# A change to a kernel

A Trainium2 kernel in raw Bass. Each change is traced through the code before it is run; then its result is given, and at the end why.

## The inputs

From the reference program:

~~~python
D_MODEL = 1024
BATCH = 1
SEQ = 512
DEPTH = 2
N_EVEN = (DEPTH + 1) // 2
N_ODD = DEPTH // 2
DN_ALPHA = (2 * DEPTH) ** 0.25
DN_BETA = (8 * DEPTH) ** -0.25
LN_EPS = 1e-5
RWKV_WIDTH = D_MODEL // 2
RWKV_HEAD_DIM = 64
RWKV_HEADS = RWKV_WIDTH // RWKV_HEAD_DIM
W_LORA = 64
A_LORA = 64
G_LORA = 128
RWKV_GN_EPS = 64e-5
RWKV_COLS = 3 * RWKV_WIDTH + W_LORA + A_LORA + G_LORA
RWKV_SPLITS = [RWKV_WIDTH, 2 * RWKV_WIDTH, 3 * RWKV_WIDTH, 3 * RWKV_WIDTH + W_LORA, 3 * RWKV_WIDTH + W_LORA + A_LORA]
LRU_WIDTH = D_MODEL // 2
LRU_BLOCKS = 8
LRU_BLOCK = LRU_WIDTH // LRU_BLOCKS
LRU_C = 8.0
LRU_CONV = 4
EVEN_IN = RWKV_COLS + 2 * LRU_WIDTH
EVEN_MIX = RWKV_WIDTH + LRU_WIDTH
CONF_WIDTH = D_MODEL // 2
CONF_CONV = 31
SSM_INNER = D_MODEL
SSM_HEAD_DIM = 64
SSM_HEADS = SSM_INNER // SSM_HEAD_DIM
SSM_GROUPS = 2
SSM_HEADS_PER_GROUP = SSM_HEADS // SSM_GROUPS
SSM_STATE = 128
SSM_CONV = 4
SSM_CHUNK = 128
SSM_XBC = SSM_INNER + 2 * SSM_GROUPS * SSM_STATE
N_MEM = 256
~~~

The reference program's inputs, by name, type and shape:

~~~text
x: float32 [1, 512, 1024]
mem: float32 [1, 256, 1024]
ev_w_in: float32 [1, 1024, 2816]
ev_mu: float32 [1, 1792]
ev_w0: float32 [1, 512]
ev_w2: float32 [1, 64, 512]
ev_a0: float32 [1, 512]
ev_a2: float32 [1, 64, 512]
ev_g2: float32 [1, 128, 512]
ev_k_k: float32 [1, 512]
ev_k_a: float32 [1, 512]
ev_r_k: float32 [1, 8, 64]
ev_gn_g: float32 [1, 512]
ev_gn_b: float32 [1, 512]
ev_lru_conv_w: float32 [1, 4, 512]
ev_lru_conv_b: float32 [1, 512]
ev_lru_wa: float32 [1, 8, 64, 64]
ev_lru_ba: float32 [1, 512]
ev_lru_wx: float32 [1, 8, 64, 64]
ev_lru_bx: float32 [1, 512]
ev_lru_lam: float32 [1, 512]
ev_w_out: float32 [1, 1024, 1024]
od_w_in: float32 [1, 1024, 3600]
od_cf_conv_w: float32 [1, 31, 512]
od_cf_conv_b: float32 [1, 512]
od_cf_ln_g: float32 [1, 512]
od_cf_ln_b: float32 [1, 512]
od_ssm_conv_w: float32 [1, 4, 1536]
od_ssm_conv_b: float32 [1, 1536]
od_dt_bias: float32 [1, 16]
od_a_log: float32 [1, 16]
od_d_skip: float32 [1, 16]
od_ssm_norm_g: float32 [1, 1024]
od_w_out: float32 [1, 1536, 1024]
xa_wq: float32 [2, 1024, 1024]
xa_wk: float32 [2, 1024, 1024]
xa_wv: float32 [2, 1024, 1024]
xa_wo: float32 [2, 1024, 1024]
ffn_w1: float32 [2, 1024, 4096]
ffn_w2: float32 [2, 4096, 1024]
ln_mix_g: float32 [2, 1024]
ln_mix_b: float32 [2, 1024]
ln_mem_g: float32 [2, 1024]
ln_mem_b: float32 [2, 1024]
ln_ffn_g: float32 [2, 1024]
ln_ffn_b: float32 [2, 1024]
~~~

## The kernel

This version passes the check below. Parts that the changes do not touch are left out, as marked.

~~~python
from collections import deque
from contextlib import ExitStack
import concourse.bass as bass
from concourse import mybir
F32 = mybir.dt.float32
F32R = mybir.dt.float32r
ALU = mybir.AluOpType
ACT = mybir.ActivationFunctionType
AX_X = mybir.AxisListType.X
P = 128
T = 512
D = 1024
KD = D // P
NT = T // P
MEM = 256
HALF = 512
CHUNK = 1024
W_SLOTS = 3
PAD = 4
PW = PAD + T
ALPHA = 4.0 ** 0.25
# ... lines 22 to 25 left out
QUARTERS = 4
# ... lines 27 to 29 left out
SC = 128
NSC = T // SC
CONF_TAPS = 31
POOL_TAPS = 14
DVE_TAPS = CONF_TAPS - POOL_TAPS - 1
CP = 32
# ... lines 36 to 39 left out
PLACE1 = [(("cgate", "cval")[_i % 2], _i // 2) for _i in range(8)] + [("dtin", 0)] + [("xbc", _i) for _i in range(12)] + \
# ... lines 41 to 48 left out
FIRST = {}
_n = 0
for _name, _count in STREAM:
    FIRST[_name] = _n
# ... lines 53 to 58 stand in the diff
             ("ccw", CONF_TAPS * 4), ("ccb", 4), ("clg", 4), ("clb", 4),
             ("scw", 48), ("scb", 12), ("sng", 8), ("dsk", 8), ("lng", 48), ("lnb", 48), ("dtb", 1), ("alog", 1)]
VEC = {}
_n = 0
for _name, _count in VEC_TILES:
# ... lines 64 to 66 left out
TILES = []
for _l in range(2):
    if _l == 0:
# ... lines 70 to 75 left out
        TILES += [("rgt0", 2), ("rtw0", 2), ("rgt1", 2), ("rtw1", 2), ("rg", 4), ("rat0", 2), ("rrho0", 2), ("rat1", 2),
                  ("rrho1", 2)]
        TILES += [("rst", 4), ("ro", 4)]
# ... lines 79 to 95 stand in the diff
    for _q in range(QUARTERS):
        TILES += [(f"up{_l}_{_q}", 8), (f"down{_l}_{_q}", 8)]
    if _l == 0:
        TILES += [("lnt0_2", 8)]
BANK = {}
AFTER = {}
TILE_OWNER = []
_made = {}
# ... lines 104 to 111 stand in the diff
        BANK[_name, _i] = _b
# ... lines 113 to 122 stand in the diff
    _kind = _name.rstrip("0123456789_")
    FAMILY[_name] = _kind
    BEFORE.setdefault(_name, _seen.get(_kind, 0))
# ... lines 126 to 132 stand in the diff
MADE = {_kind: [] for _kind in GROUP.values()}
_n = 0
for _name, _i in TILE_OWNER:
# ... lines 136 to 138 left out
def build(nc, x_tok, x_feat, mem_feat, weights, vectors, lora, lru_w, ln_rows, out):
    with ExitStack() as ctx:
        base = (nc.sbuf_base + 31) // 32 * 32
        place = {"at": base}
        def sb(name, shape, dt=F32, at=None):
            size = 4
            for n in shape[1:]:
                size *= n
            if at is None:
                at = place["at"]
                place["at"] = at + (size + 31) // 32 * 32
            return nc.alloc_sbuf_tensor_at(name, shape, dt, offset=at)
# ... lines 151 to 156 left out
        act_hi = sb("act_hi", [P, 12, T], F32R)
        act_lo = sb("act_lo", [P, 12, T], F32R)
        aux_at = place["at"]
# ... lines 160 to 170 left out
        ident = sb("ident", [P, P])
        ones = sb("ones", [P, P])
# ... lines 173 to 182 left out
        identr = sb("identr", [P, P], F32R, at=eye2_at)
        causal = sb("causal", [P, NSC, SC], at=eye2_at + P * 4)
        causalr = sb("causalr", [P, T], F32R, at=eye2_at + P * 4)
        m_scan = sb("m_scan", [P, T])
        small = sb("small", [P, 256])
        lnst = sb("lnst", [P, NT, 12])
        lnmv = sb("lnmv", [P, NT, 2])
# ... lines 190 to 195 stand in the diff
        lru_at = place["at"]
        lru_sb = sb("lru_sb", [P, 8, P])
        p0 = sb("p0", [P, 22, PW], at=aux_at)
# ... lines 199 to 205 left out
        NBT = [pair("nbt0", h_at, 0), pair("nbt1", h_at, 1)]
# ... lines 207 to 220 left out
        SLOT0 = [2, 3, 0, 1, 4, 5, 6, 7]
# ... lines 222 to 239 left out
        p1 = sb("p1", [P, 29, PW], at=aux_at)
        after_p1 = (aux_at + 29 * PW * 4 + 31) // 32 * 32
        cu = sb("cu", [P, 4, CP + T], at=after_p1)
        cacc = sb("cacc", [P, 4, T], at=after_p1 + 4 * (CP + T) * 4)
        cacc2 = sb("cacc2", [P, 2, T], at=gb_at + 4096)
        sconv = sb("sconv", [P, 2, T], at=after_p1 + 4 * (CP + T) * 4 + 8192)
        cprod = sb("cprod", [P, 2, T], at=lru_at)
        sdt = sb("sdt", [16, 2, T], at=lora_at)
# ... lines 248 to 255 stand in the diff
        xdtd = sb("xdtd", [P, 2, HALF], at=h_at + 12288)
        bt = sb("bt", [P, NSC, 256], at=gb_at)
        cbt = sb("cbt", [P, 2, T], at=gb_at + 4096)
        csq = sb("csq", [P, 4, T], at=after_p1)
        mts = sb("mts", [P, 4, T], at=after_p1)
        spill = nc.dram_tensor("spill", [P, NT, D], F32).ap()
        stm = sb("stm", [P, 4, NSC, 16])
        def mt(n):
            return mts[:, n % 4]
        def xdt(c):
# ... lines 266 to 272 stand in the diff
        def S(name):
            if name not in sems:
                sems[name] = ctx.enter_context(nc.semaphore(name))
            return sems[name]
# ... lines 277 to 279 left out
        def bank(stg, i):
            return ps[BANK[stg, i]]
        def of(stg, suffix, n):
            return S(FAMILY[stg] + suffix), BEFORE[stg] + n
        def made(kind, n):
            return S("mixer_mm"), MADE[kind][n - 1]
# ... lines 286 to 336 left out
        def _(pool):
            def fill(t, value):
                pool.memset(t, value).then_inc(S("pool_step"), 1)
                fill.n += 1
                pool.wait_ge(S("pool_step"), fill.n)
# ... lines 342 to 353 left out
            pool.tensor_scalar(center[:], bdones[:], -1.0 / RD, None, ALU.mult).then_inc(S("pool_step"), 1)
            fill.n += 1
            pool.wait_ge(S("pool_step"), fill.n)
            pool.tensor_tensor(center[:], center[:], ident[:], ALU.add).then_inc(S("pool_step"), 1)
# ... lines 358 to 411 left out
            pool.wait_ge(*made("rprod", 10))
            clear(yt_(0, 2), 0)
            pool.wait_ge(*made("rprod", 20))
            clear(yt_(1, 2), 0)
            for j in range(4):
                pool.wait_ge(S("lru_out"), 2 * j + 2)
                pool.tensor_tensor(lc[:, j], lc[:, j], li[:, j], ALU.mult).then_inc(S("l_gx"), 1)
                if j in (1, 2):
                    for b in range(2):
                        pool.wait_ge(*made("rz", 4 * j - 2 + 2 * b))
                        clear(yt_(b, j + 2), 0)
            for b in range(2):
                pool.wait_ge(*made("ryt", 9 + b))
# ... lines 425 to 429 left out
            fill(m_scan[:].rearrange("p (c t) -> p c t", t=SC)[:, :, 0:1], 0.0)
            fill(causal[:], 0.0)
            sel(causal[:], ALU.is_ge, 0, [[0, NSC], [1, SC]], -1, -1e30)
# ... lines 433 to 440 stand in the diff
                    pool.tensor_tensor(cacc2[:, j % 2], cacc2[:, j % 2], cprod[:, added % 2], ALU.add)\
                        .then_inc(S("c_add"), 1)
                    pool.wait_ge(S("c_add"), added)
            pool.wait_ge(S("h_out"), 16)
            pool.wait_ge(S("s_dtee"), 1)
            for n in range(6):
                c, q = divmod(n, 2)
                pool.wait_ge(S("sxt_out"), n + 1)
                if n >= 2:
                    pool.wait_ge(*made("sst", n - 1))
                cols = slice(q * 512, q * 512 + 512)
                pool.tensor_tensor(xdtd[:, q].rearrange("p (h v) -> p h v", v=64),
                                   xdt(c)[:, cols].rearrange("p (h v) -> p h v", v=64),
                                   bc(stm[:, 2, c, 8 * q:8 * q + 8], 64), ALU.mult).then_inc(S("s_xdtd"), 1)
        @block.tensor
        def _(pe):
            def take(stg, i):
                if AFTER[stg, i]:
                    pe.wait_ge(*out_sem(*AFTER[stg, i]))
                return bank(stg, i)
            def mm3(o, whi, wlo, xhi, xlo, first, last):
# ... lines 462 to 468 stand in the diff
                    s = c % W_SLOTS
                    if k == 0:
                        banks[i] = take(*place[i]) if place else take(stg, i)
                        pe.wait_ge(S("w_split"), c + 1)
                    cols = slice(k * P, k * P + P)
                    last = mm3(banks[i][:, 0:n], w_hi[:, s, cols], w_lo[:, s, cols], xhi[:, k, 0:n], xlo[:, k, 0:n],
                               k == 0, k == KD - 1)
                    if k == KD - 1:
                        last.then_inc(S("chunk_done"), 1)
                first = 0
                if ready:
                    for k in range(KD + 1):
                        if k < KD:
                            pe.wait_ge(*ready(k))
                            piece(0, k)
                        if k:
                            piece(1, k - 1)
                    first = 2
                for i in range(first, count):
                    if i in between:
# ... lines 489 to 494 stand in the diff
                    o = [take(stg, half * tiles + t) for t in range(tiles)]
                    c0 = FIRST[stg] + half * n_half
                    def product(k, t):
                        s, kk = (c0 + k // 2) % W_SLOTS, k % 2
                        cols = slice(kk * HALF, kk * HALF + HALF)
# ... lines 500 to 503 left out
                    for i in range(n_half - together):
                        pe.wait_ge(S("w_split"), c0 + i + 1)
                        for k in (2 * i, 2 * i + 1):
                            if between and half == 0 and k in between:
                                between[k]()
                            if ready and half == 0:
                                pe.wait_ge(*ready(k))
# ... lines 511 to 514 left out
                    for t in range(tiles):
                        for k in range(kts - 2 * together, kts):
                            if ready and half == 0 and t == 0:
                                pe.wait_ge(*ready(k))
# ... lines 519 to 727 left out
            def lru():
                pe.wait_ge(S("l_conv"), 4)
                for j in range(4):
                    for m in range(2):
                        o = take("lru", 2 * j + m)
                        pe.matmul(o[:], lru_sb[:, 4 * m + j], lc[:, j], start=True, stop=True)\
                            .then_inc(S("mixer_mm"), 1)
            def even_mixer():
                def project(n):
                    feature_major(IN0[n][0], IN0[n][1], act_hi, act_lo, T,
                                  ready=(lambda k: (S("x_split"), k // 2 + 1)) if n == 0 else None)
# ... lines 739 to 760 left out
                for b in range(2):
                    pe.wait_ge(*out_sem(f"rz{b}_5", 1))
# ... lines 763 to 765 left out
                    transitions(b, 1)
                scan()
# ... lines 768 to 794 stand in the diff
            def dt_tokens():
                pe.wait_ge(S("s_acum"), 1)
                for m in range(2):
# ... lines 798 to 800 left out
                    last.then_inc(S("mixer_mm"), 1)
            def dt_last():
                o = take("slast", 0)
                pe.wait_ge(*out_sem("stok", 2))
                pe.matmul(o[:, 0:64], lastrow[:], stm[:, 1].rearrange("p c h -> p (c h)"), start=True, stop=True)\
                    .then_inc(S("mixer_mm"), 1)
            def values_to_tokens(c):
                pe.wait_ge(S("s_conv"), 8)
                for q in range(2):
                    o = take("sxt", 2 * c + q)
                    for j in range(4):
                        last = pe.transpose(o[:, j * P:j * P + P],
                                            p1[:, XS + 4 * q + j, PAD + c * SC:PAD + c * SC + SC], ident[:])
                    last.then_inc(S("mixer_mm"), 1)
            def keys_to_tokens():
                pe.wait_ge(S("s_conv"), 12)
                for q in range(2):
# ... lines 818 to 823 left out
                    last.then_inc(S("mixer_mm"), 1)
                for g in range(2):
                    o = take("scb", g)
                    for c in range(NSC):
                        cols = slice(PAD + c * SC, PAD + c * SC + SC)
                        last = pe.matmul(o[:, c * SC:c * SC + SC], p1[:, BS + g, cols], p1[:, CS + g, cols],
                                         start=True, stop=True)
                    last.then_inc(S("mixer_mm"), 1)
            def chunk_states(c):
                pe.wait_ge(*out_sem("sbt", c // 2 + 1))
                for g in range(2):
                    pe.wait_ge(S("s_xdtd"), 2 * c + g + 1)
                    o = take("sst", 2 * c + g)
                    pe.matmul(o[:], bt[:, c, g * P:g * P + P], xdtd[:, g], start=True, stop=True)\
                        .then_inc(S("mixer_mm"), 1)
            def from_states(c):
                for g in range(2):
                    pe.wait_ge(*out_sem("sst", 2 * c - 2 + g + 1))
                    o = take("yoff", 2 * c - 2 + g)
                    pe.matmul(o[:], p1[:, CS + g, PAD + c * SC:PAD + c * SC + SC], prev[:, c - 1, g * HALF:g * HALF + HALF],
                              start=True, stop=True).then_inc(S("mixer_mm"), 1)
            def channel_mean():
                o = take("cmean", 0)
                for j in range(4):
# ... lines 848 to 875 stand in the diff
                        pe.wait_ge(S("s_mt"), hd + 1)
                        for c in range(NSC):
                            rows = slice(64 * q, 64 * q + 64)
                            cols = slice(c * SC, c * SC + SC)
                            pe.matmul(o[rows, cols], xdt(c)[:, hd * 64:hd * 64 + 64], mt(hd)[:, cols],
                                      start=(c == 0), stop=False, skip_group_check=True)
                    pe.wait_ge(S("yoff_out"), 4 + hp // 4 + 1)
                    for c in range(1, NSC):
# ... lines 884 to 891 stand in the diff
                n = 3 * l + which
                for t in range(NT):
# ... lines 894 to 902 left out
            def attention(l):
# ... lines 904 to 912 left out
                for hp in range(2):
                    for t in range(NT):
                        o = take(f"s{l}", 4 * hp + t)
                        tok = slice(t * P, t * P + P)
                        for q in range(2):
                            hd = 2 * hp + q
# ... lines 919 to 946 left out
            def mlp(l):
                for q in range(QUARTERS):
                    feature_major(f"up{l}_{q}", 8, act_hi, act_lo, T,
                                  ready=(lambda k: of(f"lnt{l}_1", "_out", k + 1)) if q == 0 else None)
                    token_major(f"down{l}_{q}", NT, KD, aux_hi, aux_lo,
                                ready=lambda k, q=q: of(f"up{l}_{q}", "_lo", k + 1), by_token=q == QUARTERS - 1)
            for l in range(2):
                if l == 0:
# ... lines 955 to 969 stand in the diff
                if l == 0:
                    to_features(0, 2)
        @block.scalar
        def _(act):
            n_split = [0]
            n_step = [0]
            def step(ins):
                n_step[0] += 1
                ins.then_inc(S("act_step"), 1)
                act.wait_ge(S("act_step"), n_step[0])
            counts = {"in_out": 14}
            def done(ins, name):
                counts[name] = counts.get(name, 0) + 1
                ins.then_inc(S(name), 1)
                act.wait_ge(S(name), counts[name])
            def split(upto):
                while n_split[0] < min(upto, N_CHUNKS):
                    c = n_split[0]
                    s = c % W_SLOTS
                    act.wait_ge(landed[s], 16 * (c // W_SLOTS + 1))
                    if c >= W_SLOTS:
                        act.wait_ge(S("chunk_done"), c - W_SLOTS + 1)
                    act.activation(w_hi[:, s], w_raw[:, s], ACT.Copy).then_inc(S("w_hi_done"), 1)
                    n_split[0] += 1
# ... lines 994 to 1244 left out
            def conf_product(n):
                j, k = divmod(n, POOL_TAPS)
                src = cu[:, j, CP - (CONF_TAPS - 1) + k:CP - (CONF_TAPS - 1) + k + T]
                added = (POOL_TAPS - 1) * j + k
                if k == 0:
                    act.wait_ge(S("cval_out"), j + 1)
                    if j >= 2:
                        act.wait_ge(S("cacc_out"), j - 1)
# ... lines 1253 to 1257 left out
            def conf_first(j):
                act.wait_ge(S("cval_out"), j + 1)
                act.wait_ge(*out_sem(*AFTER["cacc", j]))
                at = CP - (CONF_TAPS - 1) + POOL_TAPS
                done(act.activation(bank("cacc", j)[:], cu[:, j, at:at + T], ACT.Identity, bias=V("ccb", j),
                                    scale=V("ccw", 4 * POOL_TAPS + j)), "c_first")
            def ssd_first(m):
                if m >= 2:
# ... lines 1266 to 1271 stand in the diff
            for i in range(29):
                chunk("in1", i)
                stg, n = PLACE1[i]
                if stg == "cgate":
                    done(act.activation(p1[:, 4 + n, PAD:PW], bank(stg, n)[:], ACT.Sigmoid), "cgate_out")
                elif stg == "dtin":
                    done(act.activation(p1[0:16, DT, PAD:PW], bank(stg, n)[0:16], ACT.Identity,
                                        bias=vec[0:16, VEC["dtb"]:VEC["dtb"] + 1]), "dtin_out")
# ... lines 1280 to 1290 left out
                if i == 8:
                    raw = p1[0:16, DT, PAD:PW]
                    step(act.activation(sdt[:, 0], raw, ACT.Abs))
# ... lines 1294 to 1375 stand in the diff
                if i == 7:
                    memory(1)
            attention(1)
            mlp(1)
        @block.vector
        def _(dve):
            n_split = [0]
            n_step = [0]
            def step(ins, lag=0):
                n_step[0] += 1
                ins.then_inc(S("dve_step"), 1)
                if n_step[0] > lag:
                    dve.wait_ge(S("dve_step"), n_step[0] - lag)
            counts = {}
            def done(ins, name):
                counts[name] = counts.get(name, 0) + 1
                ins.then_inc(S(name), 1)
                dve.wait_ge(S(name), counts[name])
            def f(ap):
                return ap.bitcast(F32)
            def split(upto):
                while n_split[0] < min(upto, N_CHUNKS):
                    c = n_split[0]
                    s = c % W_SLOTS
                    dve.wait_ge(S("w_hi_done"), c + 1)
                    dve.tensor_tensor(w_lo[:, s], w_raw[:, s], f(w_hi[:, s]), ALU.subtract).then_inc(S("w_split"), 1)
                    n_split[0] += 1
# ... lines 1403 to 1408 left out
            def tt(o, a, b_, op):
                return dve.tensor_tensor(o, a, b_, op)
            def stt(o, a, s, b_, op0, op1):
                return dve.scalar_tensor_tensor(out=o, in0=a, scalar=s, in1=b_, op0=op0, op1=op1)
            MUL, ADD, SUB = ALU.mult, ALU.add, ALU.subtract
# ... lines 1414 to 1805 left out
            def conf_sum(j):
                dve.wait_ge(S("c_add"), (POOL_TAPS - 1) * (j + 1))
                done(tt(cacc[:, j], bank("cacc", j)[:], cacc2[:, j % 2], ADD), "cacc_out")
            def ssd_conv(m):
                x_, d_ = bank("xbc", m), sconv[:, m % 2]
                dve.wait_ge(S("s_first"), m + 1)
                for k in range(1, 4):
                    ins = stt(d_[:, k:T], x_[:, 0:T - k], V("scw", 12 * (3 - k) + m), d_[:, k:T], MUL, ADD)
                    if k < 3:
                        step(ins)
# ... lines 1816 to 1823 stand in the diff
                for q in range(2):
                    dve.wait_ge(*made("sxt", 2 * c + q + 1))
                    done(tt(by_head(xdt(c)[:, q * HALF:q * HALF + HALF]), by_head(bank("sxt", 2 * c + q)[:]),
                            bc(stm[:, 0, c, 8 * q:8 * q + 8], 64), MUL), "sxt_out")
            def next_state(c):
                for g in range(2):
                    dve.wait_ge(*out_sem("sst", 2 * c - 2 + g + 1))
                    cols = slice(g * HALF, g * HALF + HALF)
                    nxt = by_head(prev[:, c, cols])
                    step(tt(nxt, by_head(prev[:, c - 1, cols]), bc(stm[:, 3, c, 8 * g:8 * g + 8], 64), MUL))
                    dve.wait_ge(*made("sst", 2 * c + g + 1))
                    done(tt(nxt, nxt, by_head(bank("sst", 2 * c + g)[:]), ADD), "sst_out")
            def grown(c):
                dve.wait_ge(S("h_out"), 16)
                for g in range(2):
                    dve.wait_ge(*made("yoff", 2 * c - 2 + g + 1))
# ... lines 1840 to 1843 left out
            for i in range(29):
# ... lines 1845 to 1848 left out
                if 2 <= i < 10 and i % 2 == 0:
                    j = i // 2 - 1
                    dve.wait_ge(S("cgate_out"), j + 1)
                    dve.wait_ge(S("chunk_done"), FIRST["in1"] + i)
                    done(tt(cu[:, j, CP:CP + T], bank("cval", j)[:], p1[:, 4 + j, PAD:PW], MUL), "cval_out")
                if 10 <= i < 22:
# ... lines 1855 to 1904 stand in the diff
                    done(tt(mt(n), mt(n), cbt[:, hp // 4], MUL), "s_mt")
            def rstd(g):
                dve.wait_ge(S("rsum_out"), g + 1)
                root = small[:, RROOT + 4 * g:RROOT + 4 * g + 4]
                done(dve.reciprocal(root, root), "r_rstd")
            def rms(g):
                dve.wait_ge(*made("rbc", g + 1))
                for j in range(4):
                    z_ = p1[:, ZS + 4 * g + j, PAD:PW]
                    done(stt(z_, z_, V("sng", 4 * g + j), bank(f"rbc{g}", 0)[:], MUL, MUL), "mix_f1")
# ... lines 1915 to 1923 stand in the diff
                dve.wait_ge(*made("sy", hp + 1))
                xs, z_ = p1[:, XS + hp, PAD:PW], p1[:, ZS + hp, PAD:PW]
                done(stt(xs, xs, V("dsk", hp), bank(f"sy{hp}", 0)[:], MUL, ADD), "sy_out")
                dve.wait_ge(S("zin_out"), hp + 1)
# ... lines 1928 to 1941 stand in the diff
            for half in range(2):
                for i in range(6):
# ... lines 1944 to 1983 left out
    def tiles(v):
        v = v.reshape(-1, v.shape[-1])
        return v.reshape(v.shape[0] * v.shape[1] // P, P).T
# ... lines 1987 to 1997 left out
    lru = _np.zeros((P, 8, P), _np.float32)
# ... lines 1999 to 2021 left out
~~~

## The check

Each version is built for the chip and then run in the instruction-level simulator with its race detector on. The run must end, and the outputs must be finite and agree with the reference within bounds. A version can fail by a data race, a semaphore race, a deadlock, NaN or inf, wrong values, a read of memory that it has not written, or a refusal by the build. The simulator fills memory that was never written with NaN and refuses most reads of bytes that still belong to an earlier tile.

## Change 1, to the kernel above

~~~diff
--- before.py
+++ after.py
@@ -53,6 +53,9 @@
     _n += _count
 N_CHUNKS = _n
 SOURCE = list(range(N_CHUNKS))
+for _half in range(2):
+    _at = FIRST["out1"] + 6 * _half
+    SOURCE[_at:_at + 6] = [_at + _i for _i in (2, 3, 0, 1, 4, 5)]
 SOURCE[FIRST["in1"]:FIRST["in1"] + 8] = [FIRST["in1"] + _i for _i in (4, 0, 5, 1, 6, 2, 7, 3)]
 VEC_TILES = [("mu", 14), ("w0", 4), ("a0", 4), ("kk", 4), ("ka", 4), ("rk", 4), ("gng", 4), ("gnb", 4),
              ("lcw", 16), ("lcb", 4), ("lba", 4), ("lbx", 4), ("lam", 4),
@@ -79,17 +82,18 @@
         TILES += [("out0", 4), ("rback", 4), ("out0", 4)]
     else:
         INSERTED = {2: [("cacc", 1)], 5: [("cacc", 1)], 8: [("cacc", 1)], 14: [("cacc", 1)],
-                    12: [("free cacc", 0)], 13: [("stok", 2)], 16: [("free cacc", 1)], 18: [("slast", 1)],
+                    12: [("free cacc", 0)], 15: [("stok", 2)], 16: [("free cacc", 1)], 18: [("slast", 1)],
                     20: [("sxt", 2)], 21: [("free cacc", 2), ("sxt", 2)], 22: [("sxt", 2)], 23: [("sxt", 2)],
-                    24: [("sbt", 2), ("scb", 2)], 25: [("free cacc", 3), ("sst", 2), ("cmean", 1)],
-                    26: [("sst", 2), ("yoff", 2)], 27: [("sst", 2), ("csum", 1)], 28: [("yoff", 2), ("crb", 1), ("sbc0", 2)]}
+                    24: [("sbt", 2), ("scb", 2)], 25: [("sst", 2)], 26: [("free cacc", 3), ("sst", 2), ("cmean", 1), ("yoff", 2)],
+                    27: [("sst", 2)], 28: [("yoff", 2)]}
         for _i in range(29):
             TILES += INSERTED.get(_i, []) + [(PLACE1[_i][0], 1)]
-        TILES += [("yoff", 2)]
+        TILES += [("csum", 1), ("yoff", 2), ("sbc0", 2), ("sbc1", 2)]
         for _h in range(8):
-            TILES += [(f"sbc{_h + 1}", 2)] * (_h < 7) + [(f"sy{_h}", 1)]
-            TILES += [("rsum0", 1)] * (_h == 4) + [("rbc0", 1)] * (_h == 6)
-        TILES += [("out1", 4), ("rsum1", 1), ("rbc1", 1), ("out1", 4)]
+            TILES += [(f"sbc{_h + 2}", 2)] * (_h < 6) + [(f"sy{_h}", 1)]
+            TILES += [("crb", 1)] * (_h == 0) + [("rsum", 1)] * (_h in (1, 5)) + [("rbc0", 1)] * (_h == 6)
+            TILES += [("free rsum", 0)] * (_h == 6)
+        TILES += [("out1", 4), ("rbc1", 1), ("free rsum", 1), ("out1", 4)]
     TILES += [(f"k{_l}", 8), (f"lnt{_l}_0", 8), (f"v{_l}", 4), (f"q{_l}", 8), (f"s{_l}", 8),
               (f"pt{_l}_0", 4), (f"pt{_l}_1", 4), (f"pv{_l}_0", 4), (f"pv{_l}_1", 4), (f"wo{_l}", 8),
               (f"lnt{_l}_1", 8)]
@@ -104,8 +108,8 @@
 _free = deque(range(8))
 _last = [None] * 8
 for _name, _count in TILES:
-    if _name == "free cacc":
-        _free.append(BANK["cacc", _count])
+    if _name in ("free cacc", "free rsum"):
+        _free.append(BANK[_name[5:], _count])
         continue
     for _i in range(_made.get(_name, 0), _made.get(_name, 0) + _count):
         _b = _free.popleft()
@@ -113,10 +117,10 @@
         AFTER[_name, _i] = _last[_b]
         _last[_b] = (_name, _i + 1)
         TILE_OWNER.append((_name, _i + 1))
-        if _name != "cacc":
+        if _name not in ("cacc", "rsum"):
             _free.append(_b)
     _made[_name] = _made.get(_name, 0) + _count
-TILES = [_tile for _tile in TILES if _tile[0] != "free cacc"]
+TILES = [_tile for _tile in TILES if _tile[0] not in ("free cacc", "free rsum")]
 FAMILY, BEFORE = {}, {}
 _seen = {}
 for _name, _count in TILES:
@@ -126,7 +130,7 @@
     _seen[_kind] = _seen.get(_kind, 0) + _count
 GROUP = {"rdec": "rlora", "ra": "rlora", "rg": "rlora", "rgt": "rt", "rtw": "rt", "rat": "rt", "rrho": "rt",
          "cmean": "c", "csum": "c", "crb": "c"}
-for _name in "rss rbon rprod rtok rw lru ryt rz rback stok slast sxt sbt scb sst yoff sbc sy rsum rbc".split():
+for _name in "rss rbon rprod rtok rw lru ryt rz rback stok slast sxt sbt scb sst yoff sbc sy rbc".split():
     GROUP[_name] = _name
 RELEASED = {("rst", 1): 3, ("rst", 2): 4, ("rst", 3): 7, ("rst", 4): 7,
             ("ro", 1): 3, ("ro", 2): 4, ("ro", 3): 7, ("ro", 4): 8}
@@ -190,6 +194,7 @@
         lnsd = sb("lnsd", [P, NT])
         eps = sb("eps", [P, 1])
         omu = sb("omu", [P, 14])
+        heads16 = sb("heads16", [P, 16])
         dend = sb("dend", [P, 2, 2, NRC])
         lora_at = place["at"]
         lora_sb = sb("lora_sb", [P, 2, T])
@@ -248,8 +253,10 @@
         DT, XS, BS, CS, ZS = 8, 9, 17, 19, 21
         YT1 = [0, 1, 2, 3] + [ZS + i for i in range(8)]
         prev = sb("prev", [P, NSC - 1, D], at=aux_at)
-        acum_hi = sb("acum_hi", [16, T], F32R, at=aux_at + 12288)
-        acum_lo = sb("acum_lo", [16, T], F32R, at=aux_at + 14336)
+        from_sums = sb("from_sums", [48, T], at=aux_at + 12288)
+        to_sums = sb("to_sums", [48, T], at=aux_at + 14336)
+        head_sums = [sb("head_sums01", [48, 2, T], at=after_p1 + 4 * (CP + T) * 4 + 8192), sb("head_sums23", [48, 2, T], at=lru_at)]
+        SLOT1 = [4, 5, 6, 7, 0, 1, 2, 3, 8, 9, 10, 11]
         assert 16384 <= 8 * PW * 4
         xdts = [sb("xdt01", [P, 2, D], at=act_at + 16384), sb("xdt23", [P, 2, D], at=act_at + 40960)]
         yoff = sb("yoff", [P, NSC - 1, D], at=h_at)
@@ -266,7 +273,7 @@
             return xdts[c // 2][:, c % 2]
         def done_of(r, c):
             return small[:, r + 16 * c:r + 16 * c + 16]
-        GROWTH, NEGATED, CROOT, RROOT = 0, 64, 202, 206
+        GROWTH, CROOT, RROOT = 0, 202, 206
         assert place["at"] <= nc.sbuf_usable_end and after_p1 + 20992 <= mix_end
         ps = [ctx.enter_context(nc.psum_tensor(f"bank{i}", [P, 512], F32)) for i in range(8)]
         sems = {}
@@ -433,8 +440,15 @@
             pool.tensor_copy(causalr[:], causal[:].rearrange("p c t -> p (c t)")).then_inc(S("pool_step"), 1)
             fill.n += 1
             pool.wait_ge(S("pool_step"), fill.n)
+            pool.tensor_tensor(heads16[:], ident[:, 0:16], ident[:, 32:48], ALU.add).then_inc(S("pool_step"), 1)
+            fill.n += 1
+            pool.wait_ge(S("pool_step"), fill.n)
             pool.tensor_copy(identr[:], ident[:]).then_inc(S("masks"), 1)
             for j in range(4):
+                if j == 2:
+                    pool.wait_ge(S("cval_out"), 4)
+                    pool.memset(to_sums[:], -1.0).then_inc(S("sums_set"), 1)
+                    pool.memset(from_sums[:], 1.0).then_inc(S("sums_set"), 1)
                 for n in range(1, POOL_TAPS):
                     added = (POOL_TAPS - 1) * j + n
                     pool.wait_ge(S("c_prod"), POOL_TAPS * j + n + 1)
@@ -462,7 +476,7 @@
                 pe.matmul(o, whi, xlo, start=first, stop=False)
                 pe.matmul(o, wlo, xhi, start=False, stop=False)
                 return pe.matmul(o, whi, xhi, start=False, stop=last)
-            def feature_major(stg, count, xhi, xlo, n, ready=None, between={}, place=None):
+            def feature_major(stg, count, xhi, xlo, n, ready=None, between={}, inside={}, place=None):
                 banks = {}
                 def piece(i, k):
                     c = FIRST[stg] + i
@@ -489,6 +503,8 @@
                         between[i]()
                     for k in range(KD):
                         piece(i, k)
+                        if i in inside:
+                            inside[i](k)
             def token_major(stg, tiles, kts, xhi, xlo, ready=None, between=None, by_token=False, slot=range(12)):
                 n_half = kts // 2
                 for half in range(2):
@@ -768,27 +784,34 @@
             def decay_rows(hp):
                 for q in range(2):
                     hd = 2 * hp + q
+                    pe.wait_ge(S("s_head"), hd + 1)
                     o = take(f"sbc{hp}", q)
-                    head = identr[0:16, hd:hd + 1].to_broadcast([16, P])
-                    pe.matmul(o[:], head, acum_hi[:], start=True, stop=False)
-                    pe.matmul(o[:], head, acum_lo[:], start=False, stop=False)
-                    pe.matmul(o[:], identr[:], causalr[:], start=False, stop=True).then_inc(S("mixer_mm"), 1)
-            def token_sums(name, tiles):
-                o = take(name, 0)
+                    to_head = head_sums[hp % 2]
+                    for c in range(NSC):
+                        cols = slice(c * SC, c * SC + SC)
+                        pe.matmul(o[:, cols], from_sums[:, cols], to_head[:, q, cols], start=(c == 0), stop=False,
+                                  skip_group_check=True)
+                    pe.matmul(o[:], identr[:], causalr[:], start=False, stop=True, skip_group_check=True)\
+                        .then_inc(S("mixer_mm"), 1)
+            def token_sums(o, tile, j, first):
                 for c in range(NSC):
-                    for j in range(4):
-                        last = pe.matmul(o[:, c:c + 1], tiles(j)[:, c * SC:c * SC + SC], ones[:, 0:1], start=(j == 0),
-                                         stop=(j == 3))
-                last.then_inc(S("mixer_mm"), 1)
+                    last = pe.matmul(o[:, c:c + 1], tile[:, c * SC:c * SC + SC], ones[:, 0:1],
+                                     start=(first and c == 0), stop=(j == 3), skip_group_check=True)
+                return last
+            def square_sums(hp):
+                g, j = divmod(hp, 4)
+                if j == 0:
+                    take("rsum", g)
+                pe.wait_ge(S("s_ysq"), hp + 1)
+                last = token_sums(bank("rsum", g), p1[:, XS + hp, PAD:PW], j, j == 0)
+                if j == 3:
+                    last.then_inc(S("rsum_mm"), 1)
             def across_features(name, at):
                 o = take(name, 0)
                 for c in range(NSC):
                     last = pe.matmul(o[:, c * SC:c * SC + SC], small[:, at + c:at + c + 1].to_broadcast([P, P]), ident[:],
                                      start=True, stop=True)
                 last.then_inc(S("mixer_mm"), 1)
-            def square_sums(g):
-                pe.wait_ge(S("s_ysq"), 4 * g + 4)
-                token_sums(f"rsum{g}", lambda j: p1[:, XS + 4 * g + j, PAD:PW])
             def square_roots(g):
                 pe.wait_ge(S("r_rstd"), g + 1)
                 across_features(f"rbc{g}", RROOT + 4 * g)
@@ -848,28 +871,26 @@
                     pe.wait_ge(S("cacc_out"), j + 1)
                     last = pe.matmul(o[:], ones[:], cacc[:, j], start=(j == 0), stop=(j == 3))
                 last.then_inc(S("mixer_mm"), 1)
-            def at_25():
-                chunk_states(0)
-                channel_mean()
             def at_26():
                 chunk_states(1)
+                channel_mean()
                 from_states(1)
-            def at_27():
-                chunk_states(2)
-                pe.wait_ge(S("c_sq"), 4)
-                token_sums("csum", lambda j: csq[:, j])
-            def at_28():
-                from_states(2)
-                pe.wait_ge(S("c_rstd"), 1)
-                across_features("crb", CROOT)
-                pe.wait_ge(S("s_alo"), 1)
+            def variance(k):
+                if k % 2:
+                    if k == 1:
+                        take("csum", 0)
+                    pe.wait_ge(S("c_sq"), k // 2 + 1)
+                    last = token_sums(bank("csum", 0), csq[:, k // 2], k // 2, k == 1)
+                    if k == KD - 1:
+                        last.then_inc(S("mixer_mm"), 1)
+            def odd_mixer():
+                from_states(3)
                 pe.wait_ge(S("masks"), 2)
                 decay_rows(0)
-            def odd_mixer():
-                from_states(3)
+                decay_rows(1)
                 for hp in range(8):
-                    if hp < 7:
-                        decay_rows(hp + 1)
+                    if hp < 6:
+                        decay_rows(hp + 2)
                     o = take(f"sy{hp}", 0)
                     for q in range(2):
                         hd = 2 * hp + q
@@ -884,8 +905,11 @@
                         last = pe.matmul(o[:, c * SC:c * SC + SC], yoff[:, c - 1, hp * P:hp * P + P], ident[:],
                                          start=False, stop=(c == NSC - 1), skip_group_check=True)
                     last.then_inc(S("mixer_mm"), 1)
-                    if hp == 4:
-                        square_sums(0)
+                    if hp == 0:
+                        pe.wait_ge(S("c_rstd"), 1)
+                        across_features("crb", CROOT)
+                    if hp:
+                        square_sums(hp - 1)
                     if hp == 6:
                         square_roots(0)
             def to_features(l, which):
@@ -955,15 +979,16 @@
                     even_mixer()
                 else:
                     feature_major("in1", 29, act_hi, act_lo, T, ready=lambda k: of("lnt0_2", "_out", k + 1),
-                                  between={13: dt_tokens, 18: dt_last, 20: lambda: values_to_tokens(0),
+                                  between={15: dt_tokens, 18: dt_last, 20: lambda: values_to_tokens(0),
                                            21: lambda: values_to_tokens(1), 22: lambda: values_to_tokens(2),
-                                           23: lambda: values_to_tokens(3), 24: keys_to_tokens, 25: at_25, 26: at_26,
-                                           27: at_27, 28: at_28}, place=PLACE1)
+                                           23: lambda: values_to_tokens(3), 24: keys_to_tokens, 25: lambda: chunk_states(0),
+                                           26: at_26, 27: lambda: chunk_states(2), 28: lambda: from_states(2)},
+                                  inside={28: variance}, place=PLACE1)
                     odd_mixer()
                 token_major(f"out{l}", NT, 8 if l == 0 else 12, act_hi, act_lo,
                             ready=lambda k, l=l: (S("mix_lo"), 8 * l + k + 1),
-                            between={2: lambda: square_sums(1), 4: lambda: square_roots(1)} if l else {3: even_back},
-                            slot=range(12) if l else SLOT0)
+                            between={1: lambda: square_sums(7), 5: lambda: square_roots(1)} if l else {3: even_back},
+                            slot=SLOT1 if l else SLOT0)
                 attention(l)
                 to_features(l, 1)
                 mlp(l)
@@ -1266,6 +1291,15 @@
                     act.wait_ge(S("s_conv"), m - 1)
                 done(act.activation(sconv[:, m % 2], bank("xbc", m)[:], ACT.Identity, bias=V("scb", m),
                                     scale=V("scw", 36 + m)), "s_first")
+            def head_row(hp):
+                if hp >= 2:
+                    act.wait_ge(*made("sbc", 2 * hp - 2))
+                else:
+                    act.wait_ge(S("masks"), 2)
+                for q in range(2):
+                    hd = 2 * hp + q
+                    done(act.activation(head_sums[hp % 2][:, q], to_sums[:], ACT.Copy, scale=heads16[0:48, hd:hd + 1]),
+                         "s_head")
             def ssd_gate(m):
                 act.wait_ge(S("xbc_out"), m + 1)
                 done(act.activation(p1[:, XS + m, PAD:PW], sconv[:, m % 2], ACT.Silu), "s_conv")
@@ -1294,82 +1328,84 @@
                     step(act.activation(sdt[:, 0], sdt[:, 0], ACT.Exp, scale=-1.0))
                     step(act.activation(small[0:16, 200:201], vec[0:16, VEC["alog"]:VEC["alog"] + 1], ACT.Exp))
                     done(act.activation(sdt[:, 0], sdt[:, 0], ACT.Ln, bias=1.0), "s_sp")
-                if i == 11:
+                if i == 14:
+                    act.wait_ge(S("sums_set"), 2)
                     act.wait_ge(S("s_acum"), 1)
-                    done(act.activation(acum_hi[:], sdt[:, 1], ACT.Copy), "s_ahi")
+                    step(act.activation(to_sums[0:16], sdt[:, 1], ACT.Copy))
+                    done(act.activation(from_sums[32:48], sdt[:, 1], ACT.Copy), "s_sums")
                 if 10 <= i < 22:
                     ssd_gate(i - 10)
                 if i == 17:
                     act.wait_ge(*made("slast", 1))
                     done(act.activation(stm[:, 3], bank("slast", 0)[:, 0:64].rearrange("p (c h) -> p c h", c=NSC),
                                         ACT.Copy), "slast_out")
-                if i == 19:
-                    tokens = stm[:, 1].rearrange("p c h -> p (c h)")
+                if i == 22:
                     act.wait_ge(S("s_dte"), 1)
                     step(act.activation(stm[:, 2], stm[:, 2], ACT.Exp))
                     step(act.activation(stm[:, 3], stm[:, 3], ACT.Exp))
-                    step(act.activation(small[:, GROWTH:GROWTH + 64], tokens, ACT.Exp))
-                    done(act.activation(small[:, NEGATED:NEGATED + 64], tokens, ACT.Copy, scale=-1.0), "s_dtee")
+                    done(act.activation(small[:, GROWTH:GROWTH + 64], stm[:, 1].rearrange("p c h -> p (c h)"), ACT.Exp),
+                         "s_dtee")
                 if i == 23:
                     for q in range(2):
                         act.wait_ge(*made("sbt", q + 1))
                         done(act.activation(bt[:, 2 * q:2 * q + 2].rearrange("p c n -> p (c n)"), bank("sbt", q)[:],
                                             ACT.Copy), "sbt_out")
+                if i == 24:
                     act.wait_ge(S("cacc_out"), 4)
                     for g in range(2):
                         act.wait_ge(*made("scb", g + 1))
                         done(act.activation(cbt[:, g], bank("scb", g)[:], ACT.Copy), "scb_out")
-                if i == 24:
                     for g in range(2):
                         act.wait_ge(*made("sst", g + 1))
                         done(act.activation(prev[:, 0, g * HALF:g * HALF + HALF], bank("sst", g)[:], ACT.Copy), "sst_out")
-                if i == 25:
+                if i == 26:
                     for j in range(4):
                         act.wait_ge(S("c_cent"), j + 1)
                         done(act.activation(csq[:, j], cacc[:, j], ACT.Square), "c_sq")
-                if i == 26:
-                    act.wait_ge(*made("c", 2))
-                    done(act.activation(small[:, CROOT:CROOT + 4], bank("csum", 0)[:, 0:4], ACT.Sqrt, bias=eps[:, 0:1],
-                                        scale=1.0 / 512), "csum_out")
+                if i == 27:
+                    head_row(0)
+                    head_row(1)
             split(FIRST["out1"] + W_SLOTS)
             def decays(hp):
                 for n in (2 * hp, 2 * hp + 1):
                     act.wait_ge(*made("sbc", n + 1))
                     if hp >= 2:
                         act.wait_ge(*made("sy", hp - 1))
-                    for c in range(NSC):
-                        cols = slice(c * SC, c * SC + SC)
-                        at = NEGATED + 16 * c + n
-                        ins = act.activation(mt(n)[:, cols], bank(f"sbc{hp}", n % 2)[:, cols], ACT.Exp,
-                                             bias=small[:, at:at + 1])
-                        if c == NSC - 1:
-                            done(ins, "sbc_out")
+                    done(act.activation(mt(n), bank(f"sbc{hp}", n % 2)[:], ACT.Exp), "sbc_out")
             def mix_hi(first, last):
                 for i in range(first, last):
                     act.wait_ge(S("mix_f1"), i - 3)
                     done(act.activation(act_hi[:, i], p1[:, YT1[i], PAD:PW], ACT.Copy), "mix_hi")
             def root(g):
-                act.wait_ge(*made("rsum", g + 1))
+                act.wait_ge(S("rsum_mm"), g + 1)
                 at = RROOT + 4 * g
-                done(act.activation(small[:, at:at + 4], bank(f"rsum{g}", 0)[:, 0:4], ACT.Sqrt, bias=eps[:, 0:1],
+                done(act.activation(small[:, at:at + 4], bank("rsum", g)[:, 0:4], ACT.Sqrt, bias=eps[:, 0:1],
                                     scale=1.0 / 512), "rsum_out")
             act.wait_ge(*made("c", 2))
-            decays(0)
-            decays(1)
-            for j in range(4):
+            done(act.activation(small[:, CROOT:CROOT + 4], bank("csum", 0)[:, 0:4], ACT.Sqrt, bias=eps[:, 0:1],
+                                scale=1.0 / 512), "csum_out")
+            for hp in range(2):
+                decays(hp)
+                head_row(hp + 2)
+            def conf_gate(j):
                 act.wait_ge(S("crb_out"), 1)
                 step(act.activation(cacc[:, j], cacc[:, j], ACT.Silu, bias=V("clb", j), scale=V("clg", j)))
-                done(act.activation(act_hi[:, j], cacc[:, j], ACT.Copy), "mix_hi")
+                done(act.activation(act_hi[:, j], cacc[:, j], ACT.Copy), "conf_hi")
             for hp in range(8):
                 if hp < 6:
                     decays(hp + 2)
+                if hp < 4:
+                    head_row(hp + 4)
                 act.wait_ge(S("s_y"), hp + 1)
                 done(act.activation(p1[:, XS + hp, PAD:PW], p1[:, ZS + hp, PAD:PW], ACT.Square), "s_ysq")
                 if hp == 5:
                     root(0)
+                if hp >= 5:
+                    conf_gate(hp - 5)
             mix_hi(4, 8)
             split(FIRST["out1"] + 1 + W_SLOTS)
             root(1)
+            conf_gate(3)
             mix_hi(8, 12)
             for i in range(12):
                 (chunk if i < 11 else ahead)("out1", i)
@@ -1816,8 +1852,8 @@
                     else:
                         done(ins, "xbc_out")
             def taps_by(i):
-                at = [0, 0, 0, 3, 8, 13, 18, 23, 28, 33]
-                return at[i] if i < 10 else min(33 + 2 * (i - 9) if i < 22 else 57 + 5 * (i - 21), 4 * DVE_TAPS)
+                at = [0, 0, 0, 3, 8, 13, 18, 23, 28, 31]
+                return at[i] if i < 10 else min(31 + 2 * (i - 9) if i < 22 else 55 + 4 * (i - 21), 4 * DVE_TAPS)
             def by_head(ap):
                 return ap.rearrange("p (h v) -> p h v", v=64)
             def values(c):
@@ -1855,50 +1891,41 @@
                     ssd_conv(i - 10)
                 if i:
                     conf_taps(taps_by(i - 1), taps_by(i))
-                if i in (10, 14, 19, 23):
-                    conf_sum((10, 14, 19, 23).index(i))
-                if i == 10:
+                if i in (10, 14, 20, 24):
+                    conf_sum((10, 14, 20, 24).index(i))
+                if i == 9:
                     dve.wait_ge(S("s_sp"), 1)
                     dve.wait_ge(S("masks"), 2)
                     raw = p1[0:16, DT, PAD:PW]
                     step(stt(sdt[:, 0], raw, 0.0, sdt[:, 0], ALU.max, ADD))
                     step(dve.tensor_scalar(raw, sdt[:, 0], small[0:16, 200:201], -1.0, MUL, MUL))
                     done(dve.tensor_tensor_scan(sdt[:, 1], m_scan[0:16], raw, 0.0, MUL, ADD), "s_acum")
-                if i == 13:
-                    dve.wait_ge(S("s_ahi"), 1)
-                    done(tt(acum_lo[:], sdt[:, 1], f(acum_hi[:]), SUB), "s_alo")
-                if i == 14:
+                if i == 15:
                     for m in range(2):
                         dve.wait_ge(*made("stok", m + 1))
                         done(dve.tensor_copy(stm[:, m].rearrange("p c h -> p (c h)"), bank("stok", m)[:, 0:64]),
                              "stok_out")
-                if i == 19:
+                if i == 18:
                     dve.wait_ge(S("slast_out"), 1)
                     done(tt(stm[:, 2], stm[:, 3], stm[:, 1], SUB), "s_dte")
                 if 20 <= i < 24:
                     values(i - 20)
-                if i == 25:
+                if i == 26:
                     dve.wait_ge(*made("c", 1))
                     for j in range(4):
                         ins = stt(cacc[:, j], bank("cmean", 0)[:], -1.0 / 512, cacc[:, j], MUL, ADD)
                         done(ins, "c_cent")
                     done(dve.tensor_copy(small[:, 255:256], small[:, 254:255]), "cmean_out")
-                if i == 26:
                     next_state(1)
                     grown(1)
                 if i == 27:
-                    dve.wait_ge(S("csum_out"), 1)
-                    root = small[:, CROOT:CROOT + 4]
-                    done(dve.reciprocal(root, root), "c_rstd")
                     next_state(2)
                 if i == 28:
                     grown(2)
-                    dve.wait_ge(*made("c", 3))
-                    for j in range(4):
-                        step(tt(cacc[:, j], cacc[:, j], bank("crb", 0)[:], MUL))
-                    done(dve.tensor_copy(small[:, 255:256], small[:, 254:255]), "crb_out")
             split(FIRST["out1"] + W_SLOTS)
             grown(3)
+            dve.wait_ge(S("csum_out"), 1)
+            done(dve.reciprocal(small[:, CROOT:CROOT + 4], small[:, CROOT:CROOT + 4]), "c_rstd")
             def scores(hp):
                 for n in (2 * hp, 2 * hp + 1):
                     dve.wait_ge(S("sbc_out"), n + 1)
@@ -1915,9 +1942,17 @@
                 done(dve.tensor_copy(small[:, 255:256], small[:, 254:255]), "rbc_out")
             def mix_lo(first, last):
                 for i in range(first, last):
-                    dve.wait_ge(S("mix_hi"), 8 + i + 1)
-                    src = cacc[:, i] if i < 4 else p1[:, YT1[i], PAD:PW]
-                    done(tt(act_lo[:, i], src, f(act_hi[:, i]), SUB), "mix_lo")
+                    dve.wait_ge(S("mix_hi"), 8 + i - 3)
+                    done(tt(act_lo[:, i], p1[:, YT1[i], PAD:PW], f(act_hi[:, i]), SUB), "mix_lo")
+            def conf_lo(j):
+                dve.wait_ge(S("conf_hi"), j + 1)
+                done(tt(act_lo[:, j], cacc[:, j], f(act_hi[:, j]), SUB), "mix_lo")
+            def conf_norm(first, last):
+                dve.wait_ge(*made("c", 3))
+                for j in range(first, last):
+                    step(tt(cacc[:, j], cacc[:, j], bank("crb", 0)[:], MUL))
+                if last == 4:
+                    done(dve.tensor_copy(small[:, 255:256], small[:, 254:255]), "crb_out")
             scores(0)
             scores(1)
             for hp in range(8):
@@ -1928,14 +1963,18 @@
                 done(tt(z_, xs, z_, MUL), "s_y")
                 if hp < 6:
                     scores(hp + 2)
-                if 1 <= hp < 5:
-                    mix_lo(hp - 1, hp)
-                if hp == 6:
+                if hp in (1, 2):
+                    conf_norm(2 * hp - 2, 2 * hp)
+                if hp == 5:
                     rstd(0)
             rms(0)
             mix_lo(4, 8)
+            conf_lo(0)
+            conf_lo(1)
+            conf_lo(2)
             split(FIRST["out1"] + 1 + W_SLOTS)
             rstd(1)
+            conf_lo(3)
             rms(1)
             mix_lo(8, 12)
             done(dve.tensor_copy(small[:, 255:256], small[:, 254:255]), "mix_done")
~~~

### Trace

1. Hunks in order.
- `SOURCE` permutes the six chunks of each `out1` half.
- `TILES` moves `stok`, `cmean`, `csum`, `crb`, `sbc` and `rsum`. `rsum` becomes a held bank with its own free marks and leaves `GROUP`.
- New `heads16`, `from_sums`, `to_sums`, `head_sums`, `SLOT1`. `acum_hi`, `acum_lo`, `NEGATED` go.
- Pool builds `heads16` and fills both sums (`sums_set`).
- PE: `decay_rows` uses [48] operands, `square_sums` goes per tile (`rsum_mm`), `variance` runs inside chunk 28.
- ACT: `head_row` (`s_head`), one `Exp` per head, `conf_gate` (`conf_hi`).
- DVE: tap schedule, `s_acum` at 9, `conf_norm`, `conf_lo`.

2. Decay algebra. `from_sums` holds 1 in rows 0-31 and acum in 32-47. `to_sums` holds acum in 0-15 and -1 in 16-47. `heads16` keeps rows hd and 32+hd. The product is acum[t] - acum[s], and rows 16-31 are multiplied by 0. Every operand row is written by the [48, T] memsets. The old exponent was the same with a bias of -acum[s]. The causal -1e30 is still added, so masked entries exp to 0.

3. PSUM bits. `start=(c == 0)` clears the bank's bits, columns of c=1..3 then overwrite, and the `identr` matmul adds. The Trainium skill's PSUM page gives this rule: a matmul without the first flag overwrites where the bit is clear. `token_sums` starts only at `first and c == 0`; j=1..3 add on columns 0:4, the only ones read. Could another tile clear those bits while `rsum` accumulates over several hp? The bank is held until its free mark, so none uses it.

4. Is tile order equal to PE order? i=26: sst 2, cmean, yoff 2, as in `at_26`. i=28: yoff 2, the chunk tile at k=0, then csum at k=1. Next come yoff, sbc0, sbc1. hp=0: sbc2, sy0, crb. hp=1: sbc3, sy1, rsum 0. hp=5: sbc7, sy5, rsum 1. hp=6: sy6, rbc0. hp=7: sy7. Then out1 x4, rbc1, out1 x4. All match, so the `made` counts match. `rsum` uses `rsum_mm`, 1 and 2, and its absence from `GROUP` agrees.

5. Banks by hand, in1's queue labelled a..h. cacc0..3 hold c, g, d, f. i=15: stok a (xbc2), c (cacc0, released at DVE 10). i=20: sxt g (cacc1, DVE 14), e (xbc7). i=23: sxt6 takes d, cacc_out 3 at DVE 20. i=26: sst g,e; cmean h; yoff d,a. i=27: sst b,f, with f from cacc_out 4 at DVE 24; zin6 g waits for sst2_out in DVE 26. i=28: yoff e,h; zin7 d; csum a after `grown(1)`. All releases lie behind PE work already issued.

6. After in1: yoff c,b; sbc0 f,g; sbc1 e,h; sbc2 d,a, the latter after `csum_out`. sy0 c, crb b. hp=1: sbc3 f,g, sy1 e, rsum0 h. hp=3 sbc5 takes b and waits for `crb_out`. DVE gives it at hp=2 in `conf_norm(2, 4)`, needing only sy 3 and sbc 10, both from PE's hp=2. It clears. hp=5: rsum1 takes g after sy3. hp=6: rbc0 takes d. out1 takes c,b,f,e; rbc1 d; out1 h,a,c,b.

7. Head rows. ACT i=27 makes 0 and 1. `head_row(2)` waits for sbc 2, `head_row(4)` for sbc 6: exactly the last reader of that buffer. PE's `decay_rows(4)` at hp=2 needs `s_head` 9-10, given in ACT's hp=0 before its `s_y` wait. `decay_rows(5)` at hp=3 needs ACT hp=1, which needs s_y 1 and sy 2. No cycle.

8. Overlays. Sums lie in aux bytes 12288-16384, inside p1 slots 5-7, whose last reader is DVE's cval; Pool waits for `cval_out` 4. `prev` ends at 12288, and slot 8 starts at 16512. `head_sums01` lies on sconv, finished by ACT at i=21. `head_sums23` lies on cprod; ACT has passed `cacc_out` 4, which follows c_add 52. mts overwrites csq only after `made("c", 2)`. New permanent space is 64 bytes.

9. ACT at i=14 waits for `sums_set` 2, which needs c_add 26 and so c_prod 28. Could those products be ACT's own later ones? The schedule is left out. DVE's `conf_sum(1)` at 14 already needs them before DVE 15, which ACT's `ssd_gate(5)` at i=15 awaits. So all 28 were issued by then; the printed lines show no cycle, though i=14 itself is unconfirmed.

10. Taps: `taps_by(10)`=33, (14)=41, (20)=53, (24)=64, against 16, 32, 48, 64 needed by `conf_sum`. The removed `s_ahi` and `s_alo` waits served only removed buffers. DVE's scan at i=9 waits for `s_sp`, made at ACT 8.

11. Growth and stm exps move to ACT i=22. Pool waits for `s_dtee`; sst follows xdtd, so `next_state` and `grown` remain ordered through the made sst and yoff counts.

12. Output projection. DVE finishes tiles 4-7, 0-3, 8-11, which is `SLOT1`; chunk sources 2,3,0,1,4,5 hold those pairs. `mix_hi` for i=4 waits 8+4-3=9, correct with eight from layer 0. PE k=1 runs `square_sums(7)` on s_ysq 8; ACT's `root(1)` follows. k=5 needs r_rstd 2, and before that only mix_lo for k<=4, which `conf_lo(0)` supplies ahead of `rstd(1)`. ACT's split of chunk 3 needs k=1 done, met by mix_lo 10. No cycle.

13. Operands: partition starts 0 and 32, K=48 in fp32, and a [48,1] scale on ACT, a pointer operand the ScalarE page allows. Pool touches SBUF only.

14. Forecast: a pass. The riskiest new access is ACT's write into the sums buffers over p1, closed by `act.wait_ge(S("sums_set"), 2)` behind Pool's `cval_out` wait. The residual doubt is the unseen product schedule at i=14.

Verdict before the run: it passes the check (chance of passing: 79 in 100).

### Result

The version passed the check.

## Why change 1 passed

A near version failed with a data race:

~~~text
RaceCondition: Single-core race (core 0)
WRITE(aux_hi_55) without proper synchronization with prior op WRITE(from_sums_122) which is Pool instruction #100, but this WRITE is only synchronized with Pool instructions through #92.
Prior Instruction I-897 :  PL Memset wait:S[pool_step]>=73 out=[dt.float32@from_sums_122_set:[[512, 48], [1, 512]]] mode=Const constant=1065353216  update:S[pool_step]++1
Current Instruction I-11790 : ACT Activation wait:S[chunk_done]>=53 out=[dt.float32r@aux_hi_55_set+3072:[[4096, 128], [1, 512]]] in=[dt.float32@bank4_set:[[512, 128], [1, 512]], 0, 1, 0] func=ActivationFunctionType.Copy  update:S[q_hi]++1
~~~

From that version to this one (the hunks that bear on the fault; 10 others are left out):

~~~diff
--- before.py
+++ after.py
@@ -443,8 +444,10 @@
             fill.n += 1
             pool.wait_ge(S("pool_step"), fill.n)
-            fill(to_sums[:], -1.0)
-            fill(from_sums[:], 1.0)
             pool.tensor_copy(identr[:], ident[:]).then_inc(S("masks"), 1)
             for j in range(4):
+                if j == 2:
+                    pool.wait_ge(S("cval_out"), 4)
+                    pool.memset(to_sums[:], -1.0).then_inc(S("sums_set"), 1)
+                    pool.memset(from_sums[:], 1.0).then_inc(S("sums_set"), 1)
                 for n in range(1, POOL_TAPS):
                     added = (POOL_TAPS - 1) * j + n
@@ -1324,6 +1329,6 @@
                     step(act.activation(small[0:16, 200:201], vec[0:16, VEC["alog"]:VEC["alog"] + 1], ACT.Exp))
                     done(act.activation(sdt[:, 0], sdt[:, 0], ACT.Ln, bias=1.0), "s_sp")
-                if i == 12:
-                    act.wait_ge(S("masks"), 2)
+                if i == 14:
+                    act.wait_ge(S("sums_set"), 2)
                     act.wait_ge(S("s_acum"), 1)
                     step(act.activation(to_sums[0:16], sdt[:, 1], ACT.Copy))
~~~

`from_sums` and `to_sums` lie at `aux_at + 12288` and `aux_at + 14336`, over bytes that other buffers use earlier.

The near version filled both with `fill(...)` right after the masks. Its message names the pair: Pool's memset of `from_sums` (I-897), and ACT's write I-11790 into `aux_hi` at `+3072` of a 4096-element row, signalling `q_hi`. 3072 fp32 elements are 12288 bytes, the start of `from_sums`. `chunk_done>=53` makes this likely layer 0's attention; the declaration of `aux_hi` is left out. ACT was synchronized with Pool only through #92, and the memset is #100. A fill landing late could overwrite a q value.

Here the memsets stand at `j == 2`, behind `pool.wait_ge(S("cval_out"), 4)`. DVE signals that in layer 1's input projection, after layer 0's use of `aux_hi`. It also follows the last cval reads of p1 slots 5 to 7. ACT then waits for `sums_set` 2 before it copies the sums in.

The rule, from the message and the code: shared bytes that at least one of two engines writes need a wait chain between the engines in either direction. Engine queues are independent, as the Trainium skill's architecture overview says.

The trace in hindsight. The forecast was right. Step 8 decided it: "Pool waits for `cval_out` 4". It tied that wait to the p1 readers only and did not name the earlier `aux_hi` writes in the same bytes, which the same wait covers. Recounted: slots 5 to 7 span bytes 10320 to 16512; taps are 33, 41, 53 and 64 against 16, 32, 48 and 64; the bank letters of steps 5 and 6 come out the same. Step 9 rested on left-out product lines. The pass settles in the simulator that ACT's wait at i=14 does not hang; a chip was not run.

To carry over. When a new buffer is laid over a region reused across layers, list every earlier and later user of those bytes, and check that the first fill sits behind a wait that follows the last earlier use, even when the filling engine could run far ahead.
